# Transformer block: two attention branches and a gated feed-forward, split-precision matmuls

A Trainium2 kernel in raw Bass, and a series of changes to it. Each change is traced through the code, then its result is given.

Five engine queues run side by side and are ordered only by named semaphores. A first phase walks `jobs` for the projections and attention; a second walks `panels` for the last output columns and the feed-forward. In the second phase each weight block lands in a `quad` slot; the Scalar engine rounds it to `u_hi`, the Vector engine stores the remainder in `u_lo`, and the Tensor engine multiplies hi and lo parts in three matmuls per step. Panels form their products from seven block products `M1` to `M7` plus extra `N` units, using weight sums P, R and Z and PSUM banks that are seeded and accumulated. `piece_used`, counted once per unit, and counters such as `sum_ready`, `e_seeded` and `tail_ready` release slots, banks and stores.

## The inputs

The reference program's inputs, by name, type and shape:

~~~text
x: float32 [1, 256, 2048]
norm_mix_g: float32 [1, 2048]
w_in: float32 [1, 2048, 8448]
q_norm_a: float32 [1, 64]
k_norm_a: float32 [1, 64]
sink_a: float32 [1, 16]
t5_bias: float32 [32, 16]
q_norm_b: float32 [1, 64]
k_norm_b: float32 [1, 64]
rel_bias_b: float32 [1, 16, 513]
w_branch_a: float32 [1, 1024, 2048]
w_branch_b: float32 [1, 1024, 2048]
w_out: float32 [1, 2048, 2048]
norm_ffn_g: float32 [1, 2048]
w_ffn_gate: float32 [1, 2048, 5632]
w_ffn_up: float32 [1, 2048, 5632]
w_ffn_down: float32 [1, 5632, 2048]
~~~

## The kernel

This version passes the check below. Parts that the changes do not touch are left out, as marked.

~~~python
from contextlib import ExitStack
import numpy as np
import concourse.bass as bass
from concourse import mybir
F32 = mybir.dt.float32
F32R = mybir.dt.float32r
ACT = mybir.ActivationFunctionType
ALU = mybir.AluOpType
AX = mybir.AxisListType
P = 128
COLS = 512
GROUP = COLS // P
HD = 64
PIECE_KT = 2
CHUNK_KT = 4
RAW_SLOTS = 4
SPLIT_SLOTS = 4
BIAS_SLOTS = 4
FF_BLOCKS = 4
UNIT_KT = 4
UNIT = UNIT_KT * COLS
HI_SLOTS = 4
LO_SLOTS = 3
QUAD_SLOTS = 6
EPS = 1e-6
NEG = -1e30
REL = 384
SPINS = (6, 6, 12, 4)
ORIGIN = 255
class Job:
    def __init__(self, kind, n, weight, row0, col0, cols, kts, lhs, kt0, pair):
        self.kind = kind
        self.n = n
        self.first = n == 0
        self.weight, self.row0, self.col0, self.cols = weight, row0, col0, cols
        self.kts, self.pieces = kts, kts // PIECE_KT
        self.lhs, self.kt0 = lhs, kt0
        self.pair = pair
        self.piece0 = 0
        self.off = 0
        self.set = None
        self.slot = 0
        self.done = 0
        self.prev = self.before = None
def stepped(a, b, i, deep=True):
    j = Job(a.kind, a.n + (b.n - a.n) * i, a.weight, a.row0, a.col0 + (b.col0 - a.col0) * i, a.cols, a.kts, a.lhs,
            a.kt0, a.pair)
    j.first = a.first
    j.piece0 = a.piece0
    j.off = (b.piece0 - a.piece0) * i
    j.slot = a.slot + (b.slot - a.slot) * i
    j.done = a.done + (b.done - a.done) * i
    if a.set is not None:
        j.set = a.set + (b.set - a.set) * i
    if deep:
        j.prev = stepped(a.prev, b.prev, i, False)
        j.before = stepped(a.before, b.before, i, False)
    return j
# ... lines 59 to 109 left out
    def __init__(self, panel, name, raw, kt0):
        self.panel, self.name, self.raw, self.kt0 = panel, name, raw, kt0
        self.index = self.hi = self.lo = 0
class Panel:
    def __init__(self, n, kind, col, kts, prev):
        self.n, self.kind, self.col, self.kts, self.prev = n, kind, col, kts, prev
        self.block = self.block_slot = self.row = self.down = 0
        self.unit, self.order = {}, []
        self.slot, self.landed = {}, {}
    def add_unit(self, name, raw, kt0):
        self.unit[name] = Unit(self, name, raw, kt0)
    def add_products(self):
# ... lines 122 to 125 left out
        for half in range(2):
            for i in range(rest):
                name = f"N{2 * half + i}"
                self.add_unit(name, name, (2 + i) * UNIT_KT)
    def index(self, *names):
        return max(self.unit[name].index for name in names if name in self.unit)
    @property
    def a_done(self):
        return self.index("M2", "N0", "N1")
    @property
    def b_done(self):
        return self.index("M4", "N0", "N1")
    @property
    def c_done(self):
        return self.index("M3", "N2", "N3")
class Load:
    def __init__(self, panel, name, half, kt0):
        self.panel, self.name, self.half, self.kt0 = panel, name, half, kt0
        self.slot, self.freed = 0, None
FIRST_ORDER = ("O0", "M1", "O1", "M5", "O2", "M6", "O3", "M2", "M7", "N0", "M3", "N1", "M4")
ORDER = ("M1", "N2-", "M5", "N3-", "M6", "M2", "M7", "N0", "M3", "N1", "M4")
SHORT_ORDER = ("M1", "N2-", "M5", "N3-", "M6", "M2", "M7", "M3", "N0", "M4")
def plan_panels(kt, ff_cols, d_cols, first_index):
    last_out = Panel(-1, "out", d_cols - 1, kt, None)
    for i in range(kt // UNIT_KT):
        last_out.add_unit(f"O{i}", f"O{i}", i * UNIT_KT)
    panels = []
    def panel(kind, col, kts):
        panels.append(Panel(len(panels), kind, col, kts, panels[-1] if panels else None))
        panels[-1].add_products()
        return panels[-1]
    down = 0
    for block, ff in enumerate(range(0, ff_cols, FF_BLOCKS)):
        k = min(FF_BLOCKS, ff_cols - ff)
        for i in range(k):
            p = panel("gu", ff + i, kt)
            p.block, p.block_slot = block, i
        for m in range(d_cols // 2):
            p = panel("down", m, k * GROUP)
            p.block, p.row, p.down = block, ff * GROUP, down
            down += 1
    index = first_index
    for p in panels:
        short = p.kind == "down" and p.col == 0 and p.kts < kt
        for name in SHORT_ORDER if short else ORDER if p.n else FIRST_ORDER:
            owner = p.prev if name[-1] == "-" else last_out if name[0] == "O" else p
            if name[0:2] in owner.unit:
                p.order.append(owner.unit[name[0:2]])
        if p is panels[-1]:
            p.order += [p.unit[name] for name in ("N2", "N3") if name in p.unit]
        for u in p.order:
            u.index = index
            index += 1
    return last_out, panels
# ... lines 180 to 215 left out
def build(nc, x, norm_mix_g, w_in, q_norm_a, k_norm_a, sink_a, t5_bias, q_norm_b, k_norm_b, rel_bias_b,
          w_branch_a, w_branch_b, w_out, norm_ffn_g, w_ffn_gate, w_ffn_up, w_ffn_down, onehot, out):
    _, S, D = x.shape
    T = S // P
    KT = D // P
    NB = D // COLS
    QA, QB = w_branch_a.shape[1], w_branch_b.shape[1]
    KVA = (w_in.shape[2] - QA - 3 * QB - 2 * D) // 2
    HA = QA // HD
    KVH = KVA // HD
    PAIRS = QA // P
    NATT = 2 * PAIRS
    NH = COLS // HD
    NG = 2 * KT + 4
    HP = P // 2
    assert T == 2 and KVA == P and QA == QB and HA == t5_bias.shape[1] and S == 4 * HD
    jobs, segments = plan(D, QA, KVA, QB)
    PIECES = jobs[-1].piece0 + jobs[-1].pieces
# ... lines 234 to 236 left out
    SETS = 2 + max(j.set for j in jobs if j.set is not None)
    FIRST_OUT = next(j.piece0 for j in jobs if j.kind == "out")
# ... lines 239 to 242 left out
    with ExitStack() as ctx:
# ... lines 244 to 248 left out
        def at(name, shape, dt, offset):
            return nc.alloc_sbuf_tensor_at(name, shape, dt, offset=offset)
        def sb(name, shape, dt=F32):
            return at(name, shape, dt, take(int(np.prod(shape[1:])) * 4))
        def sem(name):
            return ctx.enter_context(nc.semaphore(name))
# ... lines 255 to 335 left out
        table = nc.dram_tensor("bias_table_a", [HA, REL], F32, kind="Internal").ap()
        bank = [ctx.enter_context(nc.psum_tensor(f"bank{i}", [P, COLS], F32)) for i in range(8)]
        S_BANK, T_BANK = 4, 6
# ... lines 339 to 391 left out
        branch_b_gated = sem("branch_b_gated")
        merged = sem("merged")
        rows_hi = sem("rows_hi")
        mT_ready = sem("mT_ready")
        fT_ready = sem("fT_ready")
        quad_landed = [sem(f"quad_landed{i}") for i in range(QUAD_SLOTS)]
        sum_ready = sem("sum_ready")
        a_summed = sem("a_summed")
        c_summed = sem("c_summed")
        part_landed = sem("part_landed")
        tail_ready = sem("tail_ready")
        out_stored = sem("out_stored")
        q_summed = sem("q_summed")
        m1_copied = sem("m1_copied")
        m5_copied = sem("m5_copied")
        c_seeded = sem("c_seeded")
        e_seeded = sem("e_seeded")
        x21_ready = sem("x21_ready")
        xs_summed = sem("xs_summed")
        xs_hi_ready = sem("xs_hi_ready")
        xs_ready = sem("xs_ready")
        f21_ready = sem("f21_ready")
        fs_summed = sem("fs_summed")
# ... lines 415 to 448 left out
        def tokens(t):
            return slice(t * P, (t + 1) * P)
# ... lines 451 to 457 left out
        def run(engine, do_job):
            for segment in segments:
                if isinstance(segment, list):
                    for j in segment:
                        do_job(j)
                else:
                    first, second, count = segment
                    with engine.Fori(0, count) as i:
                        for a, b in zip(first, second):
                            do_job(stepped(a, b, i))
        def sums(panel, name):
            return {"P": 3 * panel.n + 1, "R": 3 * panel.n + 2, "Z": 3 * panel.n + 3}[name]
        def a_bank(panel):
            return bank[0]
        def b_bank(panel):
            return bank[1]
        def c_bank(panel):
            return bank[2 + 2 * ((panel.n + 1) % 2)]
        def e_bank(panel):
            return bank[3 + 2 * ((panel.n + 1) % 2)]
        block = ctx.enter_context(nc.Block())
        @block.sync
        def _(sp):
            x_view = x[0].rearrange("(t p) d -> p t d", p=P)
            out_view = out[0].rearrange("(t p) d -> p t d", p=P)
            def load_chunk(j, q):
                c = j.piece0 // 2 + q
                slot = c % RAW_SLOTS
                if c >= RAW_SLOTS:
                    sp.wait_ge(lo_ready, 2 * (c - RAW_SLOTS) + 2 + j.off)
                w = weights[j.weight]
                rows = slice(j.row0 + q * CHUNK_KT * P, j.row0 + (q + 1) * CHUNK_KT * P)
                src = w[0, rows, bass.ds(j.col0, j.cols)].rearrange("(k p) n -> p k n", p=P)
                dst = raw[:, slot, 0:CHUNK_KT * j.cols].rearrange("p (k n) -> p k n", n=j.cols)
                sp.dma_start(dst, src).then_inc(landed[slot], 16)
            def load_first(j, k):
                width = PIECE_KT * P
                cs = slice(k * width, (k + 1) * width)
                sp.dma_start(x_rows[:, :, cs], x_view[:, :, cs]).then_inc(x_landed[k], 16)
                src = weights[j.weight][0, cs, bass.ds(j.col0, j.cols)].rearrange("(k p) n -> p k n", p=P)
                dst = raw[:, k // 2, k % 2 * PIECE_KT * COLS:(k % 2 + 1) * PIECE_KT * COLS]
                sp.dma_start(dst.rearrange("p (k n) -> p k n", n=COLS), src).then_inc(first_landed[k], 16)
            def load_bias(i):
# ... lines 501 to 510 left out
                for p0, key0, keys in parts:
                    rows = bass.AP(src.tensor, src.offset + 2 * n * pitch + origin + p0 + key0,
                                   [[1, HP], [pitch, 2], [1, keys]])
                    sp.dma_start(bias[p0:p0 + HP, slot, :, key0:key0 + keys], rows).then_inc(bias_landed[slot], 16)
            def do_job(j):
                for q in range(j.pieces // 2):
                    if j.prev is None:
                        load_first(j, 2 * q)
                        load_first(j, 2 * q + 1)
                    else:
                        load_chunk(j, q)
                    i = att_step(j, 2 * q, 6)
                    if i >= 0 and i // 2 < NATT:
                        if i == 0:
                            sp.wait_ge(table_stored, 16)
                            sp.wait_ge(masks_ready, 1)
                        load_bias(i // 2)
                if j.kind == "bb" and j.first:
                    sp.wait_ge(o_ready, NATT)
                    sp.dma_start(h[:], x_view).then_inc(h_landed, 16)
            sp.dma_start(mix_rows[:], norm_mix_g[0].rearrange("(k p) -> k p", p=P)).then_inc(mix_landed, 16)
            run(sp, do_job)
            def load_quad(load):
                panel, name, slot, freed = load.panel, load.name, load.slot, load.freed
                if freed is None:
                    if slot < RAW_SLOTS:
                        sp.wait_ge(lo_ready, PIECES - 2 * RAW_SLOTS + 2 * slot + 2)
                    else:
                        sp.wait_ge(piece_used, FIRST_OUT)
                elif freed[0] == "sum":
                    sp.wait_ge(sum_ready, sums(freed[1], "Z"))
                else:
                    sp.wait_ge(lo_ready, freed[1] + 1)
                if panel.kind == "out":
                    w, row0, col0 = w_out, load.kt0 * P, panel.col * COLS
                elif panel.kind == "gu":
                    w, row0 = (w_ffn_gate, w_ffn_up)[load.half], load.kt0 * P
                    col0 = panel.col * COLS
                else:
                    w, row0 = w_ffn_down, (panel.row + load.kt0) * P
                    col0 = (2 * panel.col + load.half) * COLS
                src = w[0, row0:row0 + UNIT_KT * P, col0:col0 + COLS].rearrange("(k p) n -> p k n", p=P)
                sp.dma_start(quad[slot][:].rearrange("p (k n) -> p k n", n=COLS), src).then_inc(quad_landed[slot], 16)
            for load in loads:
                load_quad(load)
            last = panels[-1]
            cs = slice(2 * last.col * COLS, 2 * (last.col + 1) * COLS)
            last_gu = [panel for panel in panels if panel.kind == "gu"][-1]
            sp.wait_ge(piece_used, last_gu.index("M3", "M7") + 1)
            sp.wait_ge(out_added0, 16 * (last.down - last.col))
            sp.wait_ge(out_added1, 16 * (last.down - last.col))
            sp.dma_start(part[:], out_view[:, :, cs]).then_inc(part_landed, 16)
            sp.wait_ge(tail_ready, 2)
            sp.dma_start(out_view[:, :, cs][:, :, 0:COLS], part[:, :, 0:COLS]).then_inc(out_stored, 16)
            for t in range(T):
                sp.wait_ge(tail_ready, 3 + t)
                sp.dma_start(out_view[:, t, cs][:, COLS:], part[:, t, COLS:]).then_inc(out_stored, 16)
            sp.wait_ge(out_added0, 16 * last.down)
            sp.wait_ge(out_added1, 16 * last.down)
            sp.wait_ge(out_stored, 48)
        @block.gpsimd
        def _(pool):
            steps = [0]
            def in_order(ins):
                steps[0] += 1
                ins.then_inc(pool_step, 1)
                pool.wait_ge(pool_step, steps[0])
            in_order(nc.gpsimd.memset(ident[:], 0.0))
            nc.gpsimd.affine_select(out=ident[:], in_=ident[:], compare_op=ALU.not_equal, fill=1.0, base=0,
                                    pattern=[[-1, P]], channel_multiplier=1).then_inc(ident_ready, 1)
            in_order(nc.gpsimd.memset(minus_half[:], -0.5))
            pool.dma_start(g_rows[0:KT, :], norm_ffn_g[0].rearrange("(k p) -> k p", p=P)).then_inc(g_landed, 16)
            for r, g in enumerate((q_norm_a, k_norm_a, q_norm_b, k_norm_b)):
                pool.dma_start(g_rows[KT + r:KT + r + 1, :],
                              bass.AP(g.tensor, g.offset, [[HD, 1], [0, 2], [1, HD]])).then_inc(g_landed, 16)
            pool.dma_start(sink[:], bass.AP(sink_a.tensor, sink_a.offset, [[0, P], [1, HA]])).then_inc(sink_landed, 16)
            pool.dma_start(t5[:], t5_bias).then_inc(t5_landed, 16)
            pool.dma_start(t5_hot[:], onehot).then_inc(t5_landed, 16)
            def rsqrt(dst, mean, sums, n, width, ready):
                in_order(nc.gpsimd.tensor_scalar(mean, sums, 1.0 / n, EPS, ALU.mult, ALU.add))
                nc.gpsimd.tensor_tensor(dst, mean, minus_half[:, 0:width], ALU.pow).then_inc(ready, 1)
            pool.wait_ge(x_ss_ready, T)
            rsqrt(x_rs[:], x_ms[:], x_ss[:], D, T, x_rs_ready)
            pool.wait_ge(table_copied, 1)
            pool.dma_start(table, table_sb[:]).then_inc(table_stored, 16)
            for j in (j for j in jobs if j.kind in ("qk", "kv")):
                width = T * (j.cols if j.kind == "qk" else KVA) // HD
                pool.wait_ge(q_ss_ready, j.set + 1)
                if j.set:
                    pool.wait_ge(heads_normed, j.set)
                rsqrt(q_rs[:, 0:width], q_ms[:, 0:width], q_ss[:, 0:width], HD, width, q_rs_ready)
            out_view = out[0].rearrange("(t p) d -> p t d", p=P)
            def store_h(n):
                cs = columns_of(n)
                pool.wait_ge(h_ready, n + 1)
                pool.dma_start(out_view[:, :, cs], h[:, :, cs]).then_inc(h_stored, 16)
            for n in range(NB - 1):
                store_h(n)
            def sum_q(panel):
                pool.wait_ge(quad_landed[panel.slot["22"]], panel.landed["22"])
                pool.wait_ge(sum_ready, sums(panel, "P"))
                pool.dma_start(quad[panel.slot["12"]][:], quad[panel.slot["22"]][:],
                               accum_op=ALU.add).then_inc(q_summed, 16)
            def add_out(panel, half):
                evacuated, added = ((evacuated0, out_added0), (evacuated1, out_added1))[half]
                cs = slice((2 * panel.col + half) * COLS, (2 * panel.col + half + 1) * COLS)
                pool.wait_ge(evacuated, T * (panel.down + 1))
                pool.dma_start(out_view[:, :, cs], evac[:], accum_op=ALU.add).then_inc(added, 16)
            for panel in panels:
                sum_q(panel)
                if panel.n == 0:
                    store_h(NB - 1)
                    pool.wait_ge(h_sum_ready, 1)
                    rsqrt(h_rs[:], h_ms[:], h_sum[:], D, T, h_rs_ready)
                    pool.wait_ge(h_stored, 16 * NB)
                if panel.prev is not None and panel.prev.kind == "down":
                    add_out(panel.prev, 0)
                    add_out(panel.prev, 1)
        @block.scalar
        def _(act):
            A = nc.scalar.activation
            def split_hi(j, k):
                p = j.piece0 + k
                c = p // 2
                if j.prev is None:
                    act.wait_ge(first_landed[p], 16)
                else:
# ... lines 638 to 641 left out
                A(w_hi[:, p % SPLIT_SLOTS, 0:w], raw[:, c % RAW_SLOTS, (p % 2) * w:(p % 2 + 1) * w],
                  ACT.Copy).then_inc(hi_ready, 1)
            def out_of_psum(j, dst, cols, func=ACT.Copy, scale=x_rs):
                for t in range(T):
                    ins = A(dst(t), bank[2 * j.pair + t][:, cols], func, scale=scale[:, t:t + 1])
# ... lines 647 to 653 left out
            def scaled_to_hi(n):
                act.wait_ge(scaled_ready, n + 1)
                ts = 1 if n == 0 else T
                A(xT_hi[:, groups(n), :].rearrange("p k (t s) -> p t k s", t=T)[:, 0:ts],
                  staged[:].rearrange("p t (k s) -> p t k s", k=GROUP)[:, 0:ts], ACT.Copy).then_inc(scaled_hi, 1)
# ... lines 659 to 736 left out
            def copy_probT(i):
                act.wait_ge(prob_turned, i + 1)
                A(probT[:, i % 2, 0, :], bank[T_BANK][:, 0:3 * P], ACT.Copy).then_inc(probT_ready0, 1)
            def split_o(i):
                act.wait_ge(o_summed, i + 1)
                A(oT_hi[:, (i % 2) * PAIRS + i // 2, :], bank[T_BANK][:, 0:S], ACT.Copy).then_inc(o_hi, 1)
            act.wait_ge(ident_ready, 1)
            A(sink_gap[:, 0, :], ident[:, 0:4], ACT.Copy)
            def do_job(j):
                for k in range(j.pieces):
                    if j.prev is None:
                        if k == 0:
                            act.wait_ge(g_ready, 1)
                        gained_to_hi(k)
                    split_hi(j, k)
                    if j.prev is jobs[0] and k < T:
                        for q in range(KT // PIECE_KT):
                            act.wait_ge(x_landed[q], 16)
                        A(squares[:, k, :], x_rows[:, k, :], ACT.Square,
                          accum_out=x_ss[:, k:k + 1]).then_inc(x_ss_ready, 1)
                    if j.prev is not None:
                        follow(j.prev, k)
                    a = att_step(j, k, SPLIT_SLOTS)
                    if a >= 0:
                        if a % 2 == 0 and a // 2 < NATT:
                            exp_scores(a // 2)
                        if 1 <= a // 2 <= NATT:
                            (split_o if a % 2 else copy_probT)(a // 2 - 1)
            run(act, do_job)
            def unit_hi(u):
                panel, slot = u.panel, u.panel.slot[u.raw]
                if u.name in ("M5", "M6", "M4"):
                    act.wait_ge(sum_ready, sums(panel, {"M5": "P", "M6": "R", "M4": "Z"}[u.name]))
                elif u.name == "M7":
                    act.wait_ge(q_summed, 16 * (panel.n + 1))
                else:
                    act.wait_ge(quad_landed[slot], panel.landed[u.raw])
                act.wait_ge(piece_used, u.hi_after)
                if u.hi == HI_SLOTS - 1:
                    act.wait_ge(xT_ready, KT // PIECE_KT + NB)
                A(u_hi[u.hi][:], quad[slot][:], ACT.Copy).then_inc(hi_ready, 1)
            def gate_opened(panel, t):
                if t == 0:
# ... lines 780 to 786 left out
                else:
                    act.wait_ge(piece_used, panel.b_done + 1)
                A(side_a[:, t, :], (a_bank, b_bank)[t](panel)[:], ACT.Sigmoid, scale=h_rs[:, t:t + 1]).then_inc(gate_open, 1)
            def evacuate(panel, half, t):
                if t == 0:
                    if half:
                        act.wait_ge(out_added0, 16 * (panel.down + 1))
                    elif panel.prev.kind == "down":
                        act.wait_ge(out_added1, 16 * panel.down)
                    else:
                        act.wait_ge(turned, SETS + panel.prev.col + 1)
# ... lines 798 to 805 left out
            def copy_m5(panel):
                act.wait_ge(piece_used, panel.unit["M5"].index + 1)
                if panel.n:
                    act.wait_ge(e_seeded, panel.n)
                A(m5, by_group(e_bank(panel)[:]), ACT.Copy).then_inc(m5_copied, 1)
            def copy_m1(panel):
# ... lines 812 to 817 left out
                else:
                    act.wait_ge(evacuated0, T * (before.down + 1))
                A(b_bank(panel)[:], a_bank(panel)[:], ACT.Copy).then_inc(m1_copied, 1)
            def hidden_hi(panel):
                act.wait_ge(turned, SETS + panel.col + 1)
                if panel.block_slot == 0:
                    if panel.block:
                        act.wait_ge(fs_ready, panel.block)
                    A(f21, by_group(bank[T_BANK + 1][:]), ACT.Copy).then_inc(f21_ready, 1)
                for t in range(1 if panel.block_slot == 0 else T):
                    A(fT_hi[:, groups(panel.block_slot), tokens(t)], by_group(bank[T_BANK + t][:]),
# ... lines 829 to 832 left out
            def squares_of(n):
                act.wait_ge(h_ready, n + 1)
                for t in range(T):
                    A(side_b[:, t, :], h[:, t, columns_of(n)], ACT.Square,
                      accum_out=h_ss[:, t, n:n + 1]).then_inc(h_ss_ready, 1)
            def first_unit(u):
                panel = panels[0]
                if u.name == "M6":
                    copy_m1(panel)
                if u.name == "M7":
                    copy_m5(panel)
                unit_hi(u)
                if u.name == "O1":
                    squares_of(NB - 2)
                if u.name == "O2":
                    scaled_to_hi(NB - 2)
                if u.name == "M7":
                    squares_of(NB - 1)
                if u.name == "M3":
                    scaled_to_hi(NB - 1)
            def next_unit(panel, u):
                before = panel.prev
                if u.name == "M6":
                    copy_m1(panel)
                if u.name == "M7":
                    copy_m5(panel)
                unit_hi(u)
                own = u.panel is panel
                if before.kind == "gu":
                    if u.name == "N2" and not own:
                        gate_opened(before, 0)
                    if u.name == "M5":
                        gate_opened(before, 1)
                    if u.name == "N1" or u.name == "M3" and "N1" not in panel.unit:
                        hidden_hi(before)
                    if u.name == "M4" and before.block_slot == 1:
                        forms_hi(before)
                else:
                    if u.name == "N2" and not own:
                        evacuate(before, 0, 0)
                    if u.name == "M5":
                        evacuate(before, 0, 1)
                    if u.name == "M4":
                        evacuate(before, 1, 0)
                        evacuate(before, 1, 1)
# ... lines 878 to 883 left out
        def _(dve):
            V = nc.vector
# ... lines 886 to 905 left out
            def scale_h(n, sets):
                dve.wait_ge(turned, sets)
                if n:
                    dve.wait_ge(xT_ready, KT // PIECE_KT + n)
                g0 = KT + n * GROUP
                for t in range(T):
                    ins = V.tensor_tensor(by_group(staged[:, t, :]), by_group(bank[T_BANK + t][:]),
                                          g_col[:, g0:g0 + GROUP, None].to_broadcast([P, GROUP, P]), ALU.mult)
                ins.then_inc(scaled_ready, 1)
            def scaled_to_lo(n):
                dve.wait_ge(scaled_hi, n + 1)
                turn = "p k (t s) -> p t k s"
                ts = 1 if n == 0 else T
                V.tensor_tensor(xT_lo[:, groups(n), :].rearrange(turn, t=T)[:, 0:ts],
                                staged[:].rearrange("p t (k s) -> p t k s", k=GROUP)[:, 0:ts],
                                xT_hi[:, groups(n), :].bitcast(F32).rearrange(turn, t=T)[:, 0:ts],
                                ALU.subtract).then_inc(xT_ready, 1)
# ... lines 923 to 931 left out
            def add_to_h(j, ready):
                for t in range(T):
                    ins = V.tensor_tensor(h[:, t, columns(j)], bank[2 * j.pair + t][:], h[:, t, columns(j)], ALU.add)
                ins.then_inc(ready, 1)
# ... lines 936 to 1049 left out
            def do_job(j):
                for k in range(j.pieces):
                    if j.prev is None:
                        gained_to_lo(k)
                    split_lo(j, k)
                    if j.prev is None and k == 6:
                        dve.wait_ge(table_made, 1)
                        V.tensor_copy(g_col[:, KT:NG], bank[2][:, REL:REL + NG - KT]).then_inc(g_ready, 1)
                        V.tensor_copy(table_sb[:], bank[2][0:HA, 0:REL]).then_inc(table_copied, 1)
                        dve.wait_ge(g_ready, 2)
                        for b in range(2):
                            V.tensor_scalar(gq[:, b:b + 1], g_col[:, 2 * KT + 2 * b:2 * KT + 2 * b + 1],
                                            float(HD) ** -0.5, None, ALU.mult).then_inc(g_ready, 1)
                    if j.prev is not None:
                        follow(j.prev, k)
                    a = att_step(j, k, SPLIT_SLOTS - 1)
                    if a >= 0:
                        if a % 2 == 0:
                            if a // 2 < NATT:
                                softmax_top(a // 2)
                            if 2 <= a // 2 <= NATT + 1:
                                split_o(a // 2 - 2)
                        else:
                            if 1 <= a // 2 <= NATT:
                                copy_probT(a // 2 - 1)
                            if a // 2 < NATT:
                                softmax_scale(a // 2)
            run(dve, do_job)
            def unit_lo(u):
                dve.wait_ge(hi_ready, u.index + 1)
                dve.wait_ge(piece_used, u.lo_after)
                V.tensor_tensor(u_lo[u.lo][:], quad[u.panel.slot[u.raw]][:], u_hi[u.hi][:].bitcast(F32),
                                ALU.subtract).then_inc(lo_ready, 1)
            def sum_p(panel):
                dve.wait_ge(quad_landed[panel.slot["12"]], panel.landed["12"])
                dst = quad[panel.slot["11"]][:]
                V.tensor_tensor(dst, dst, quad[panel.slot["12"]][:], ALU.add).then_inc(sum_ready, 1)
            def sum_r(panel):
                dve.wait_ge(quad_landed[panel.slot["22"]], panel.landed["22"])
                dst = quad[panel.slot["11"]][:]
                V.tensor_tensor(dst, dst, quad[panel.slot["22"]][:], ALU.add).then_inc(sum_ready, 1)
            def sum_z(panel):
                dst = quad[panel.slot["21"]][:]
                V.tensor_tensor(dst, dst, quad[panel.slot["11"]][:], ALU.add).then_inc(sum_ready, 1)
            def seed_c(panel):
                dve.wait_ge(piece_used, panel.unit["M6"].index + 1)
                two_back = panel.prev.prev if panel.prev is not None else None
                if panel.n == 1:
                    dve.wait_ge(h_ready, NB)
                if two_back is not None and two_back.kind == "down":
                    dve.wait_ge(evacuated1, T * (two_back.down + 1))
                dve.wait_ge(m5_copied, panel.n + 1)
                V.tensor_tensor(by_group(c_bank(panel)[:]), m5, by_group(b_bank(panel)[:]),
                                ALU.subtract).then_inc(c_seeded, 1)
            def seed_e(panel):
                dve.wait_ge(piece_used, panel.unit["M7"].index + 1)
                V.tensor_tensor(by_group(e_bank(panel)[:]), m5, by_group(b_bank(panel)[:]),
                                ALU.subtract).then_inc(e_seeded, 1)
            def gated(panel, t):
                dve.wait_ge(gate_open, T * panel.col + t + 1)
                V.scalar_tensor_tensor(side_a[:, t, :], (a_bank, b_bank)[t](panel)[:], h_rs[:, t:t + 1], side_a[:, t, :],
                                       ALU.mult, ALU.mult).then_inc(gate_ready, 1)
            def hidden(panel, t):
                if t:
                    dve.wait_ge(piece_used, panel.c_done + 1)
                else:
                    dve.wait_ge(c_summed, panel.n + 1)
                dve.wait_ge(gate_ready, T * panel.col + t + 1)
                V.scalar_tensor_tensor(side_a[:, t, :], (c_bank, e_bank)[t](panel)[:], h_rs[:, t:t + 1],
                                       side_a[:, t, :], ALU.mult, ALU.mult).then_inc(hidden_ready, 1)
            def hidden_lo(panel):
                top = [bank[T_BANK + t][:] for t in range(T)]
                first = panel.block_slot == 0
                dve.wait_ge(rows_hi, T * NB + hidden_turned(panel) + (1 if first else T))
                if first:
                    if panel.block == 0:
                        dve.wait_ge(h_stored, 16 * NB)
                    dve.wait_ge(f21_ready, panel.block + 1)
                    in_order(V.tensor_tensor(by_group(fs[:, 2, :]), by_group(top[0]), f21, ALU.subtract))
                if panel.block_slot == 1:
                    V.tensor_tensor(by_group(fs[:, 0, :]), f21, by_group(top[1]), ALU.subtract)
                    in_order(V.scalar_tensor_tensor(fs[:, 1, :], fs[:, 2, :], -1.0, top[1], ALU.mult, ALU.subtract))
                    V.tensor_tensor(fs[:, 3, :], fs[:, 1, :], top[0], ALU.add).then_inc(fs_summed, 1)
                for t in range(1 if first else T):
                    V.tensor_tensor(fT_lo[:, groups(panel.block_slot), tokens(t)], by_group(top[t]),
                                    fT_hi[:, groups(panel.block_slot), tokens(t)].bitcast(F32),
                                    ALU.subtract).then_inc(fT_ready, 1)
            def forms_lo(panel):
                dve.wait_ge(fs_hi_ready, panel.block + 1)
                V.tensor_tensor(fs_lo[:], fs[:], fs_hi[:].bitcast(F32), ALU.subtract).then_inc(fs_ready, 1)
            def add_last_to_h():
                dve.wait_ge(piece_used, last_out.unit[f"O{KT // UNIT_KT - 1}"].index + 1)
                for t in range(T):
                    cs = columns_of(NB - 1)
                    ins = V.tensor_tensor(h[:, t, cs], bank[2 + t][:], h[:, t, cs], ALU.add)
                ins.then_inc(h_ready, 1)
            def first_unit(u):
                panel = panels[0]
                unit_lo(u)
                if u.name == "M1":
                    sum_p(panel)
                if u.name == "O1":
                    dve.wait_ge(piece_used, PIECES)
                    add_to_h(jobs[-1], h_ready)
                if u.name == "M5":
                    sum_r(panel)
                    scale_h(NB - 2, SETS - 1)
                if u.name == "O2":
                    scaled_to_lo(NB - 2)
                if u.name == "M7":
                    seed_c(panel)
                    add_last_to_h()
                if u.name == "N0":
                    scale_h(NB - 1, SETS)
                    dve.wait_ge(h_ss_ready, T * NB)
                    V.tensor_reduce(h_sum[:], h_ss[:], AX.X, ALU.add).then_inc(h_sum_ready, 1)
                if u.name == "M3":
                    seed_e(panel)
                    scaled_to_lo(NB - 1)
                if u.name == "N1":
                    sum_z(panel)
            def next_unit(panel, u):
                before = panel.prev
                gu = before.kind == "gu"
                own = u.panel is panel
                unit_lo(u)
                if u.name == "M1":
                    sum_p(panel)
                    if gu:
                        gated(before, 0)
                if u.name == "M5" and gu:
                    gated(before, 1)
                if u.name == "N3" and not own or u.name == "M5" and "N3" not in before.unit:
                    sum_r(panel)
                if u.name == "M2":
                    sum_z(panel)
                    if gu:
                        hidden(before, 0)
                if u.name == "M7":
                    if gu:
                        hidden(before, 1)
                    seed_c(panel)
                if u.name == "M3":
                    seed_e(panel)
                if gu and (u.name == "N1" or u.name == "M3" and "N1" not in panel.unit):
                    hidden_lo(before)
                if u.name == "M4" and gu and before.block_slot == 1:
                    forms_lo(before)
            for u in panels[0].order:
                first_unit(u)
            for panel in panels[1:]:
                for u in panel.order:
                    next_unit(panel, u)
            def add_part(half, t):
                which = ((a_bank, b_bank), (c_bank, e_bank))[half][t]
                dst = part[:, t, half * COLS:(half + 1) * COLS]
                V.tensor_tensor(dst, which(panels[-1])[:], dst, ALU.add).then_inc(tail_ready, 1)
            dve.wait_ge(part_landed, 16)
            dve.wait_ge(piece_used, max(panels[-1].a_done, panels[-1].b_done) + 1)
            add_part(0, 0)
            add_part(0, 1)
            dve.wait_ge(c_summed, panels[-1].n + 1)
            add_part(1, 0)
            dve.wait_ge(piece_used, panels[-1].c_done + 1)
            add_part(1, 1)
        @block.tensor
        def _(pe):
            M = nc.tensor.matmul
            turn = nc.tensor.transpose
            def turn_x(i):
                pe.wait_ge(x_landed[i], 16)
                if i >= 4:
                    pe.wait_ge(xT_ready, i - 3)
                for c in range(2):
# ... lines 1224 to 1310 left out
            def do_job(j):
                if j.before is not None:
                    pe.wait_ge(*evacuated(j.before))
                elif j.pair == 1:
                    pe.wait_ge(table_copied, 1)
                for k in range(j.pieces):
                    a = att_step(j, k, 0)
                    if a >= 0 and a % 2 == 0 and a // 2 < NATT:
                        scores(a // 2)
                    multiply(j, k)
                    if j.prev is None and k + 2 < j.pieces:
                        turn_x(k + 2)
                    if j.prev is None and k == 5:
                        pe.wait_ge(g_landed, 16 * 5)
                        pe.wait_ge(t5_landed, 32)
                        turn(bank[2][:, REL:REL + NG - KT], g_rows[:], ident[0:NG - KT, 0:NG - KT])
                        M(bank[2][0:HA, 0:REL], t5[:], t5_hot[:], start=True, stop=True).then_inc(table_made, 1)
                    if j.prev is not None and j.prev.set is not None:
                        if k == (4 if j.prev.kind in ("qk", "kv") else 1):
                            turn_set(j.prev)
                        if k == j.pieces - 1:
                            pe.wait_ge(*set_read(j.prev))
                    if a >= 0 and 1 <= a // 2 <= NATT:
                        (values if a % 2 else turn_probs)(a // 2 - 1)
            run(pe, do_job)
            def product(u, dst, a_hi, a_lo, start):
                hi, lo = u_hi[u.hi], u_lo[u.lo]
                for k in range(UNIT_KT):
                    w = slice(k * COLS, (k + 1) * COLS)
                    M(dst[:], a_hi(k), hi[:, w], start=start and k == 0, stop=False, skip_group_check=True)
                    M(dst[:], a_lo(k), hi[:, w], start=False, stop=False, skip_group_check=True)
                    ins = M(dst[:], a_hi(k), lo[:, w], start=False, stop=k == UNIT_KT - 1, skip_group_check=True)
                return ins
            def rows_of(tiles, kt0, t):
                hi, lo = tiles
                return (lambda k: hi[:, kt0 + k, tokens(t)]), (lambda k: lo[:, kt0 + k, tokens(t)])
            def own(panel, kt0, t):
                return rows_of(flhs[panel.kind][0:2], kt0, t)
            def combined(panel, f):
                hi, lo = flhs[panel.kind][2:4]
                return (lambda k: hi[:, f, k * P:(k + 1) * P]), (lambda k: lo[:, f, k * P:(k + 1) * P])
# ... lines 1352 to 1356 left out
            def turn_hidden(panel):
# ... lines 1358 to 1361 left out
                else:
                    pe.wait_ge(scaled_ready, NB)
                for t in range(T):
                    for g in range(GROUP):
# ... lines 1366 to 1382 left out
            def unit(u):
# ... lines 1384 to 1420 left out
                if u.name == "M4":
                    pe.wait_ge(e_seeded, panel.n + 1)
                    ins = product(u, b_bank(panel), *own(panel, UNIT_KT, 1), False)
                if u.name in ("N0", "N1", "N2", "N3"):
                    left_ready(panel, u.kt0 // GROUP)
                    top, bottom = (a_bank, b_bank) if u.name in ("N0", "N1") else (c_bank, e_bank)
                    ins = product(u, top(panel), *own(panel, u.kt0, 0), False)
                    if u.index == panel.a_done:
                        ins.then_inc(a_summed, 1)
                    if u.index == panel.c_done:
                        ins.then_inc(c_summed, 1)
                    pe.wait_ge(e_seeded, panel.n + 1)
                    ins = product(u, bottom(panel), *own(panel, u.kt0, 1), False)
                ins.then_inc(piece_used, 1)
            for u in panels[0].order:
                if u.name[0] == "O":
                    out_unit(u)
                else:
                    unit(u)
                if u.name == "M1":
                    turn_h(NB - 2)
                if u.name == "M2":
# ... lines 1443 to 1448 left out
_INS = ["x", "norm_mix_g", "w_in", "q_norm_a", "k_norm_a", "sink_a", "t5_bias", "q_norm_b", "k_norm_b", "rel_bias_b",
# ... lines 1450 to 1458 left out
def kernel(**inputs):
# ... lines 1460 to 1463 left out
    for name in _INS + ["onehot"]:
        a = t5_one_hot() if name == "onehot" else np.ascontiguousarray(inputs[name])
        arrays[f"in_{name}"] = a
        args.append(nc.dram_tensor(f"in_{name}", a.shape, mybir.dt.from_np(a.dtype), kind="ExternalInput").ap())
    out = nc.dram_tensor("out", inputs["x"].shape, F32, kind="ExternalOutput").ap()
# ... lines 1469 to 1472 left out
~~~

## The check

Each version is built for the chip and then run in the instruction-level simulator with its race detector on. The run must end, and the outputs must be finite and agree with the reference within bounds. A version can fail by a data race (a PSUM bank conflict among them), a semaphore race, a deadlock, NaN or inf, wrong values, a read of memory that it has not written, or a refusal by the build. The simulator fills memory that was never written with NaN and refuses most reads of bytes that still belong to an earlier tile.

## Change 1, to the kernel above

~~~diff
--- before.py
+++ after.py
@@ -398,6 +398,7 @@
         sum_ready = sem("sum_ready")
         a_summed = sem("a_summed")
         c_summed = sem("c_summed")
+        e_left_summed = sem("e_left_summed")
         part_landed = sem("part_landed")
         tail_ready = sem("tail_ready")
         out_stored = sem("out_stored")
@@ -562,12 +563,15 @@
             sp.dma_start(part[:], out_view[:, :, cs]).then_inc(part_landed, 16)
             sp.wait_ge(tail_ready, 2)
             sp.dma_start(out_view[:, :, cs][:, :, 0:COLS], part[:, :, 0:COLS]).then_inc(out_stored, 16)
-            for t in range(T):
-                sp.wait_ge(tail_ready, 3 + t)
-                sp.dma_start(out_view[:, t, cs][:, COLS:], part[:, t, COLS:]).then_inc(out_stored, 16)
+            sp.wait_ge(tail_ready, 3)
+            sp.dma_start(out_view[:, 0, cs][:, COLS:], part[:, 0, COLS:]).then_inc(out_stored, 16)
+            for q in range(2):
+                right = slice(COLS + q * COLS // 2, COLS + (q + 1) * COLS // 2)
+                sp.wait_ge(tail_ready, 4 + q)
+                sp.dma_start(out_view[:, 1, cs][:, right], part[:, 1, right]).then_inc(out_stored, 16)
             sp.wait_ge(out_added0, 16 * last.down)
             sp.wait_ge(out_added1, 16 * last.down)
-            sp.wait_ge(out_stored, 48)
+            sp.wait_ge(out_stored, 64)
         @block.gpsimd
         def _(pool):
             steps = [0]
@@ -1200,18 +1204,20 @@
             for panel in panels[1:]:
                 for u in panel.order:
                     next_unit(panel, u)
-            def add_part(half, t):
+            def add_part(half, t, col0=0, cols=COLS):
                 which = ((a_bank, b_bank), (c_bank, e_bank))[half][t]
-                dst = part[:, t, half * COLS:(half + 1) * COLS]
-                V.tensor_tensor(dst, which(panels[-1])[:], dst, ALU.add).then_inc(tail_ready, 1)
+                dst = part[:, t, half * COLS + col0:half * COLS + col0 + cols]
+                V.tensor_tensor(dst, which(panels[-1])[:, col0:col0 + cols], dst, ALU.add).then_inc(tail_ready, 1)
             dve.wait_ge(part_landed, 16)
             dve.wait_ge(piece_used, max(panels[-1].a_done, panels[-1].b_done) + 1)
             add_part(0, 0)
             add_part(0, 1)
             dve.wait_ge(c_summed, panels[-1].n + 1)
             add_part(1, 0)
+            dve.wait_ge(e_left_summed, 1)
+            add_part(1, 1, 0, COLS // 2)
             dve.wait_ge(piece_used, panels[-1].c_done + 1)
-            add_part(1, 1)
+            add_part(1, 1, COLS // 2, COLS // 2)
         @block.tensor
         def _(pe):
             M = nc.tensor.matmul
@@ -1333,13 +1339,14 @@
                     if a >= 0 and 1 <= a // 2 <= NATT:
                         (values if a % 2 else turn_probs)(a // 2 - 1)
             run(pe, do_job)
-            def product(u, dst, a_hi, a_lo, start):
+            def product(u, dst, a_hi, a_lo, start, col0=0, cols=COLS):
                 hi, lo = u_hi[u.hi], u_lo[u.lo]
+                sums = dst[:, col0:col0 + cols]
                 for k in range(UNIT_KT):
-                    w = slice(k * COLS, (k + 1) * COLS)
-                    M(dst[:], a_hi(k), hi[:, w], start=start and k == 0, stop=False, skip_group_check=True)
-                    M(dst[:], a_lo(k), hi[:, w], start=False, stop=False, skip_group_check=True)
-                    ins = M(dst[:], a_hi(k), lo[:, w], start=False, stop=k == UNIT_KT - 1, skip_group_check=True)
+                    w = slice(k * COLS + col0, k * COLS + col0 + cols)
+                    M(sums, a_hi(k), hi[:, w], start=start and k == 0, stop=False, skip_group_check=True)
+                    M(sums, a_lo(k), hi[:, w], start=False, stop=False, skip_group_check=True)
+                    ins = M(sums, a_hi(k), lo[:, w], start=False, stop=k == UNIT_KT - 1, skip_group_check=True)
                 return ins
             def rows_of(tiles, kt0, t):
                 hi, lo = tiles
@@ -1430,7 +1437,12 @@
                     if u.index == panel.c_done:
                         ins.then_inc(c_summed, 1)
                     pe.wait_ge(e_seeded, panel.n + 1)
-                    ins = product(u, bottom(panel), *own(panel, u.kt0, 1), False)
+                    if u is panels[-1].order[-1]:
+                        half = COLS // 2
+                        product(u, bottom(panel), *own(panel, u.kt0, 1), False, 0, half).then_inc(e_left_summed, 1)
+                        ins = product(u, bottom(panel), *own(panel, u.kt0, 1), False, half, half)
+                    else:
+                        ins = product(u, bottom(panel), *own(panel, u.kt0, 1), False)
                 ins.then_inc(piece_used, 1)
             for u in panels[0].order:
                 if u.name[0] == "O":
~~~

The change splits the last unit's bottom `product` into two column halves, with `e_left_summed` releasing the left half for its own `add_part` and store. Two things are to be checked: whether the left-half `add_part` read of `e_bank` never coincides with matmul writes to that same PSUM bank, and whether `tail_ready` and `out_stored` counts match the adds and stores now issued.

In the new branch the left `product` writes columns 0 to 255 of `bottom(panel)`, and its last matmul increments `e_left_summed`. The Tensor engine then issues the right `product` with no wait in between: `UNIT_KT` = 4 steps of three matmuls, twelve writes to columns 256 to 511 of the same `e_bank`. On the Vector side `dve.wait_ge(e_left_summed, 1)` is the last wait before `add_part(1, 1, 0, COLS // 2)`, which reads columns 0 to 255 of that bank on all 128 partitions.

That wait covers the left matmuls only. 512 fp32 columns are 2,048 bytes, one bank, so the read and the right-half writes meet in one bank and in every quadrant. The Trainium skill's PSUM page states that such a pair collides even at disjoint columns and that the hardware does not arbitrate.

`tail_ready` now rises five times, and the stores wait for 2, 3, 4 and 5. Four stores of 16 give `out_stored` 64. These counts match; the unordered read of `e_bank` remains.

Verdict: it fails with a data race.

Result: the version failed with a data race.

~~~text
PsumBankConflict: PSUM bank conflict (core 0): DVE READ(bank5) and the earlier PE WRITE(bank5) both use PSUM bank 5, partitions 0-31, and nothing orders them: the earlier instruction is PE instruction #5867 and engine DVE is only synchronized with PE instructions through #5855. Two engines may not access one 2048-byte PSUM bank within the same 32-partition quadrant at the same time, reads included and whether or not their bytes overlap (here partitions 0-127 on PE and 0-127 on DVE): the bank is one single-ported RAM per partition and the hardware does not arbitrate. On trn2 the NEFF runs to completion and NRT reports TRAINIUM_NC_ERROR_TYPE_PSUM_COLLISION (NRT_EXEC_COMPLETED_WITH_ERR, code 1004), a colliding read can return corrupted data and a colliding Activation or DVE write is mostly dropped; measured for every pairing of a PE write, an Activation read or write and a DVE read or write in one block, clean across quadrants and across banks. Order the two with a semaphore wait, or put them on different banks. (neuron-cc's scheduler fences such pairs, in a pass concourse does not run; Tile serializes the accesses to each PSUM bank.)
[cut]
~~~

## Change 2, to the kernel above

~~~diff
--- before.py
+++ after.py
@@ -142,9 +142,9 @@
     def __init__(self, panel, name, half, kt0):
         self.panel, self.name, self.half, self.kt0 = panel, name, half, kt0
         self.slot, self.freed = 0, None
-FIRST_ORDER = ("O0", "M1", "O1", "M5", "O2", "M6", "O3", "M2", "M7", "N0", "M3", "N1", "M4")
+FIRST_ORDER = ("O0", "O1", "M1", "O2", "M5", "O3", "M6", "M2", "M7", "N0", "M3", "N1", "M4")
 ORDER = ("M1", "N2-", "M5", "N3-", "M6", "M2", "M7", "N0", "M3", "N1", "M4")
-SHORT_ORDER = ("M1", "N2-", "M5", "N3-", "M6", "M2", "M7", "M3", "N0", "M4")
+SHORT_ORDER = ("M1", "N2-", "M5", "N3-", "M6", "M2", "M7", "M3", "M4", "N0")
 def plan_panels(kt, ff_cols, d_cols, first_index):
     last_out = Panel(-1, "out", d_cols - 1, kt, None)
     for i in range(kt // UNIT_KT):
@@ -842,11 +842,11 @@
                 if u.name == "M7":
                     copy_m5(panel)
                 unit_hi(u)
-                if u.name == "O1":
+                if u.name == "M1":
                     squares_of(NB - 2)
-                if u.name == "O2":
+                if u.name == "M6":
                     scaled_to_hi(NB - 2)
-                if u.name == "M7":
+                if u.name == "N0":
                     squares_of(NB - 1)
                 if u.name == "M3":
                     scaled_to_hi(NB - 1)
@@ -1146,28 +1146,30 @@
             def first_unit(u):
                 panel = panels[0]
                 unit_lo(u)
-                if u.name == "M1":
-                    sum_p(panel)
                 if u.name == "O1":
                     dve.wait_ge(piece_used, PIECES)
                     add_to_h(jobs[-1], h_ready)
+                if u.name == "M1":
+                    sum_p(panel)
                 if u.name == "M5":
                     sum_r(panel)
+                if u.name == "O3":
                     scale_h(NB - 2, SETS - 1)
-                if u.name == "O2":
+                if u.name == "M6":
                     scaled_to_lo(NB - 2)
+                if u.name == "M2":
+                    add_last_to_h()
                 if u.name == "M7":
                     seed_c(panel)
-                    add_last_to_h()
                 if u.name == "N0":
                     scale_h(NB - 1, SETS)
-                    dve.wait_ge(h_ss_ready, T * NB)
-                    V.tensor_reduce(h_sum[:], h_ss[:], AX.X, ALU.add).then_inc(h_sum_ready, 1)
                 if u.name == "M3":
                     seed_e(panel)
                     scaled_to_lo(NB - 1)
-                if u.name == "N1":
                     sum_z(panel)
+                if u.name == "M4":
+                    dve.wait_ge(h_ss_ready, T * NB)
+                    V.tensor_reduce(h_sum[:], h_ss[:], AX.X, ALU.add).then_inc(h_sum_ready, 1)
             def next_unit(panel, u):
                 before = panel.prev
                 gu = before.kind == "gu"
~~~

The change reorders units in `FIRST_ORDER` and `SHORT_ORDER` and moves the Scalar and Vector engine steps attached to the first panel's units. Two things are to be checked: whether every wait in the first panel's moved `scale_h`, `scaled_to_hi`, `add_last_to_h` and `squares_of` steps is met without a cycle, and whether `M4` ahead of `N0` keeps `a_done`, `b_done` and `e_seeded` waits valid.

Vector's `add_to_h` at `O1` waits only for `PIECES`. `O1` now precedes `M1`, where `squares_of(NB - 2)` and `turn_h(NB - 2)` use those columns. `scale_h(NB - 2, SETS - 1)` comes sixth, at `O3`; `scaled_to_hi` at `M6` needs its `scaled_ready`, and `scaled_to_lo` at `M6` needs that `scaled_hi`. `add_last_to_h`, eighth at `M2`, waits for the sixth unit `O3`. It feeds `squares_of(NB - 1)` at `N0`, which feeds the reduction at `M4`. `scale_h(NB - 1, SETS)` keeps its place at `N0`, with `h_ready` now raised at `M2` instead of `M7`. `sum_p`, `sum_r` and `sum_z` keep their order, and `sum_z` at `M3` precedes `M4`. Every supplier stands before its waiter, so no circle forms.

In `SHORT_ORDER`, `a_done` is still the index of `N0`, and `b_done`, a maximum over `M4` and `N0`, moves to `N0`. `piece_used` rises once per unit in that order, so `b_done + 1` covers both products. `seed_e` runs in the `M3` step after `M7`; `M4` and the bottom product of `N0` both follow and both wait for `e_seeded`.

Verdict: it passes the check.

Result: the version passed the check.

## Change 3, to the kernel above

This one passes the check and is taken as given; a later change starts from it.

~~~diff
--- before.py
+++ after.py
@@ -1333,13 +1333,14 @@
                     if a >= 0 and 1 <= a // 2 <= NATT:
                         (values if a % 2 else turn_probs)(a // 2 - 1)
             run(pe, do_job)
-            def product(u, dst, a_hi, a_lo, start):
+            def product(u, dst, a_hi, a_lo, start, col0=0, cols=COLS):
                 hi, lo = u_hi[u.hi], u_lo[u.lo]
+                sums = dst[:, col0:col0 + cols]
                 for k in range(UNIT_KT):
-                    w = slice(k * COLS, (k + 1) * COLS)
-                    M(dst[:], a_hi(k), hi[:, w], start=start and k == 0, stop=False, skip_group_check=True)
-                    M(dst[:], a_lo(k), hi[:, w], start=False, stop=False, skip_group_check=True)
-                    ins = M(dst[:], a_hi(k), lo[:, w], start=False, stop=k == UNIT_KT - 1, skip_group_check=True)
+                    w = slice(k * COLS + col0, k * COLS + col0 + cols)
+                    M(sums, a_hi(k), hi[:, w], start=start and k == 0, stop=False, skip_group_check=True)
+                    M(sums, a_lo(k), hi[:, w], start=False, stop=False, skip_group_check=True)
+                    ins = M(sums, a_hi(k), lo[:, w], start=False, stop=k == UNIT_KT - 1, skip_group_check=True)
                 return ins
             def rows_of(tiles, kt0, t):
                 hi, lo = tiles
~~~

## Change 4, on top of change 3

This one passes the check and is taken as given; later changes start from it.

~~~diff
--- before.py
+++ after.py
@@ -398,6 +398,8 @@
         sum_ready = sem("sum_ready")
         a_summed = sem("a_summed")
         c_summed = sem("c_summed")
+        e_left_summed = sem("e_left_summed")
+        e_left_added = sem("e_left_added")
         part_landed = sem("part_landed")
         tail_ready = sem("tail_ready")
         out_stored = sem("out_stored")
@@ -562,12 +564,15 @@
             sp.dma_start(part[:], out_view[:, :, cs]).then_inc(part_landed, 16)
             sp.wait_ge(tail_ready, 2)
             sp.dma_start(out_view[:, :, cs][:, :, 0:COLS], part[:, :, 0:COLS]).then_inc(out_stored, 16)
-            for t in range(T):
-                sp.wait_ge(tail_ready, 3 + t)
-                sp.dma_start(out_view[:, t, cs][:, COLS:], part[:, t, COLS:]).then_inc(out_stored, 16)
+            sp.wait_ge(tail_ready, 3)
+            sp.dma_start(out_view[:, 0, cs][:, COLS:], part[:, 0, COLS:]).then_inc(out_stored, 16)
+            for q in range(2):
+                right = slice(COLS + q * COLS // 2, COLS + (q + 1) * COLS // 2)
+                sp.wait_ge(tail_ready, 4 + q)
+                sp.dma_start(out_view[:, 1, cs][:, right], part[:, 1, right]).then_inc(out_stored, 16)
             sp.wait_ge(out_added0, 16 * last.down)
             sp.wait_ge(out_added1, 16 * last.down)
-            sp.wait_ge(out_stored, 48)
+            sp.wait_ge(out_stored, 64)
         @block.gpsimd
         def _(pool):
             steps = [0]
@@ -1200,18 +1205,26 @@
             for panel in panels[1:]:
                 for u in panel.order:
                     next_unit(panel, u)
-            def add_part(half, t):
-                which = ((a_bank, b_bank), (c_bank, e_bank))[half][t]
-                dst = part[:, t, half * COLS:(half + 1) * COLS]
-                V.tensor_tensor(dst, which(panels[-1])[:], dst, ALU.add).then_inc(tail_ready, 1)
+            def add_part(half, t, col0=0, cols=COLS):
+                sums = ((a_bank, b_bank), (c_bank, e_bank))[half][t](panels[-1])
+                if cols < COLS and col0 == 0:
+                    sums = bank[T_BANK]
+                dst = part[:, t, half * COLS + col0:half * COLS + col0 + cols]
+                V.tensor_tensor(dst, sums[:, col0:col0 + cols], dst, ALU.add).then_inc(tail_ready, 1)
+            left = part[:, 1, COLS:COLS + COLS // 2]
             dve.wait_ge(part_landed, 16)
+            dve.wait_ge(e_seeded, panels[-1].n + 1)
+            V.tensor_tensor(left, e_bank(panels[-1])[:, 0:COLS // 2], left, ALU.add).then_inc(e_left_added, 1)
             dve.wait_ge(piece_used, max(panels[-1].a_done, panels[-1].b_done) + 1)
             add_part(0, 0)
             add_part(0, 1)
             dve.wait_ge(c_summed, panels[-1].n + 1)
             add_part(1, 0)
+            dve.wait_ge(e_left_summed, 1)
+            dve.wait_ge(e_left_added, 1)
+            add_part(1, 1, 0, COLS // 2)
             dve.wait_ge(piece_used, panels[-1].c_done + 1)
-            add_part(1, 1)
+            add_part(1, 1, COLS // 2, COLS // 2)
         @block.tensor
         def _(pe):
             M = nc.tensor.matmul
@@ -1431,7 +1444,13 @@
                     if u.index == panel.c_done:
                         ins.then_inc(c_summed, 1)
                     pe.wait_ge(e_seeded, panel.n + 1)
-                    ins = product(u, bottom(panel), *own(panel, u.kt0, 1), False)
+                    if u is panels[-1].order[-1]:
+                        half = COLS // 2
+                        product(u, bank[T_BANK], *own(panel, u.kt0, 1), True, 0, half).then_inc(e_left_summed, 1)
+                        pe.wait_ge(e_left_added, 1)
+                        ins = product(u, bottom(panel), *own(panel, u.kt0, 1), False, half, half)
+                    else:
+                        ins = product(u, bottom(panel), *own(panel, u.kt0, 1), False)
                 ins.then_inc(piece_used, 1)
             for u in panels[0].order:
                 if u.name[0] == "O":
~~~

## Change 5, on top of change 4

~~~diff
--- before.py
+++ after.py
@@ -1221,7 +1221,6 @@
             dve.wait_ge(c_summed, panels[-1].n + 1)
             add_part(1, 0)
             dve.wait_ge(e_left_summed, 1)
-            dve.wait_ge(e_left_added, 1)
             add_part(1, 1, 0, COLS // 2)
             dve.wait_ge(piece_used, panels[-1].c_done + 1)
             add_part(1, 1, COLS // 2, COLS // 2)
~~~

The change removes the Vector engine's wait on `e_left_added` before the left-half `add_part` of the last panel. Two things are to be checked: whether the remaining waits order the earlier write of `left` in `part` before that `add_part` reads it, and whether the right-half `product` into `e_bank` still starts only after the Vector engine's read of that bank.

The early add writes `left`, columns 512 to 767 of `part[:, 1]`, and increments `e_left_added`. `add_part(1, 1, 0, COLS // 2)` reads and rewrites exactly those elements. Between the two, Vector waits for `piece_used`, `c_summed` and `e_left_summed`, all raised by Tensor instructions. Tensor itself waits for `e_left_added` only in the last unit, after the left `product` that increments `e_left_summed`; the `c_summed` increment comes earlier still, on the top product.

So no remaining wait implies that the early add has finished, and the read of `left` is unordered against its write on the same engine. Three other `add_part` calls stand in between. The Trainium skill's Vector page reports that one intervening Vector operation removes such a stale read, so a chip might well read the right values here; the check's detector asks for a waited semaphore.

On the Tensor side `pe.wait_ge(e_left_added, 1)` still precedes the right-half `product`, and that increment marks the end of Vector's read of `e_bank`. The bank stays ordered; `part` does not.

Verdict: it fails with a data race.

Result: the version failed with a data race.

~~~text
RaceCondition: Single-core race (core 0)
READ(part_93) without proper synchronization with prior op WRITE(part_93) which is DVE instruction #936, but this READ is only synchronized with DVE instructions through #935.
Prior Instruction I-4421 : DVE TensorTensor wait:S[e_seeded]>=17 out=[dt.float32@part_93_set+1536:[[2048, 128], [1, 256]]] in=[dt.float32@bank5_set:[[512, 128], [1, 256]], dt.float32@part_93_set+1536:[[2048, 128], [1, 256]]] op=AluOpType.add  update:S[e_left_added]++1
Current Instruction I-4428 : DVE TensorTensor wait:S[e_left_summed]>=1 out=[dt.float32@part_93_set+1536:[[2048, 128], [1, 256]]] in=[dt.float32@bank6_set:[[512, 128], [1, 256]], dt.float32@part_93_set+1536:[[2048, 128], [1, 256]]] op=AluOpType.add  update:S[tail_ready]++1
~~~
